# A change to a kernel

A Trainium2 kernel in raw Bass. Each change is traced through the code before it is run; then its result is given, and at the end why.

## The inputs

From the reference program:

~~~python
D_MODEL = 1024
BATCH = 1
SEQ = 256
DEPTH = 1
GRID_W = 64
CTX_LEN = 256
EPS = 1e-6
N_MOD = 6
SGU_WIDTH = 1024
SGU_CHUNK = 128
SGU_GROUPS = 8
SGU_GROUP_DIM = SGU_WIDTH // SGU_GROUPS
GLA_HEADS = 4
GLA_KEY_DIM = D_MODEL // 2
GLA_VAL_DIM = D_MODEL
GLA_HEAD_K = GLA_KEY_DIM // GLA_HEADS
GLA_HEAD_V = GLA_VAL_DIM // GLA_HEADS
GLA_RANK = 16
GLA_GATE_NORMALIZER = 16.0
GLA_CHUNK = 64
D_FF = 2816
CONV_K = 3
IN_SPLITS = (SGU_WIDTH, SGU_WIDTH, GLA_KEY_DIM, GLA_VAL_DIM, D_MODEL, D_MODEL, GLA_KEY_DIM, GLA_VAL_DIM, 2 * GLA_RANK)
D_IN = sum(IN_SPLITS)
OFF_KVG = sum(IN_SPLITS[:6])
DEPTH_2 = 2
N_MIXERS = 2
N_META = 16
GDN_HEADS = 8
GDN_HEAD_DIM = 128
GDN_WIDTH = GDN_HEADS * GDN_HEAD_DIM
GDN_CONV = 4
CHUNK = 64
META_PAD = (-N_META) % CHUNK
SC_WIDTH = D_MODEL
SC_CONV = 3
FFN_CONV = 3
N_LAYERS_A = (DEPTH_2 + 1) // 2
N_LAYERS_B = DEPTH_2 // 2
ALPHA = (2.0 * DEPTH_2) ** 0.25
BETA_INIT = (8.0 * DEPTH_2) ** -0.25
LN_EPS = 1e-5
RMS_EPS = 1e-6
L2_EPS = 1e-6
def setup_inputs(seed=0):
    out = dict(first_inputs(seed))
    for name, value in second_inputs(seed + 1).items():
        if name != "x":
            out[name + "_2"] = value
    return out
def setup_inputs(seed=0):
    import zlib
    import numpy as np
    out = dict(_drawn_inputs(seed))
    spreads = {}
    factors = {'c_ctx': 3.712,
     'b_ada': 4.296,
     'sgu_ln_g': 7.745,
     'sgu_ln_b': 64.0,
     'sgu_b': 3.903,
     'gla_b2': 8.0,
     'gla_norm_g': 4.202,
     'ffn_conv_b': 8.0,
     'a_norm_2': 22.965}
    for name, (base, spread) in spreads.items():
        noise = np.random.default_rng([zlib.crc32(name.encode()), seed]).standard_normal(out[name].shape)
        drawn = base * np.exp(spread * noise) if base else spread * noise
        out[name] = __import__('jax').numpy.asarray(drawn.astype(out[name].dtype))
    for name, factor in factors.items():
        out[name] = (out[name] * factor).astype(out[name].dtype)
    return out
~~~

## The kernel

This version passes the check below. Parts that the changes do not touch are left out, as marked.

~~~python
from contextlib import ExitStack
import numpy as np
import concourse.bass as bass
from concourse import mybir
F32 = mybir.dt.float32
F32R = mybir.dt.float32r
I32 = mybir.dt.int32
ALU = mybir.AluOpType
ACT = mybir.ActivationFunctionType
ds = bass.ds
P = 128
D = 1024
KD = D // P
N1 = 256
META = 16
N2 = META + N1
FF = 2816
KF = FF // P
HG, DK, DV = 4, 128, 256
RANK = 16
GC = 64
# ... lines 22 to 24 left out
SLOTS = 4
UB = 8
# ... lines 27 to 32 left out
PV = {}
PV_N = 0
for _name, _n in PV_PARTS:
    PV[_name] = PV_N
    PV_N += _n
LINEARS = [("w_k", 4, 4), ("w_q", 4, 4), ("w_v", 8, 8), ("w_vs", 8, 8), ("w_u", 8, 8), ("w_r", 8, 8),
# ... lines 39 to 49 left out
TILES_OF = {n: t for n, t, _ in LINEARS}
# ... lines 51 to 55 left out
def bass_two_blocks(nc, a, out):
    ctx = ExitStack()
    with ctx:
# ... lines 59 to 70 left out
        w_hi = sb("w_hi", [P, SLOTS, UB, P], F32R)
        w_lo = sb("w_lo", [P, SLOTS, UB, P], F32R)
# ... lines 73 to 75 left out
        ident = sb("ident", [P, P])
        averages = sb("averages", [P, 4, P])
        over_d, over_dv, over_dh, ones = (averages[:, i] for i in range(4))
# ... lines 79 to 81 left out
        pv = sb("pv", [P, PV_N])
        mod = sb("mod", [P, 2, 48])
# ... lines 84 to 87 left out
        gain = sb("gain", [P, 3, KD])
        eps6 = sb("eps6", [P, 2])
        part_sum = sb("part_sum", [P, N2])
# ... lines 91 to 98 left out
        rstd = sb("rstd", [P, 2 * N1])
# ... lines 100 to 102 left out
        sq = sb("sq", [P, KD, N2])
# ... lines 104 to 118 left out
        ADA_RING = [0, 1, 2, 3, 0, 1, 2, 3, 0, 1, 4, 0, 1, 0, 1, 1]
# ... lines 120 to 161 left out
        u_hi = at("u_hi", [P, KD, N2], arena + 8704, F32R)
        u_lo = at("u_lo", [P, KD, N2], arena + 17408, F32R)
# ... lines 164 to 192 left out
        a3_hi = at("a3_hi", [P, KD, N2], arena + 17408, F32R)
        a3_lo = at("a3_lo", [P, KD, N2], area_a + 17408, F32R)
# ... lines 195 to 211 left out
        banks = [ctx.enter_context(nc.psum_tensor(f"bank{i}", [P, 512], F32)) for i in range(8)]
        def sems(names):
            return [sem(n) for n in names.split()]
        landed = [sem(f"landed{i}") for i in range(SLOTS)]
        hi_ready, lo_ready, unit_used, banks_free = sems("hi_ready lo_ready unit_used banks_free")
        first_in, small_in, w2_in, c_in, ctx_in, x_in, wlr_in = sems("first_in small_in w2_in c_in ctx_in x_in wlr_in")
        sgu_in, h_in, gdn_in, fills = sems("sgu_in h_in gdn_in fills")
        ada_in = sems("ada_in0 ada_in1")
        row_in = sems("row_in0 row_in1 row_in2 row_in3 row_in4")
        modrow_ready, mod_flipped = sems("modrow_ready mod_flipped")
        ada_done, mod_taken, gain_ready, row_used, csil_ready, masks_ready = sems(
            "ada_done mod_taken gain_ready row_used csil_ready masks_ready")
# ... lines 224 to 230 stand in the diff
        w2_ready, w2_split, wlr_ready, wlr_rest, lr_hi, sc_clear = sems("w2_ready w2_split wlr_ready wlr_rest lr_hi sc_clear")
        lr_done, lr_ready, z_done, t_ready, log_ready, decay_ready = sems(
            "lr_done lr_ready z_done t_ready log_ready decay_ready")
        vs_var, vs_std, vn_ready, sgu_done, mixed, gated = sems("vs_var vs_std vn_ready sgu_done mixed gated")
        diff_ready, exps_ready, kd_ready, ks_ready, qk_ready = sems("diff_ready exps_ready kd_ready ks_ready qk_ready")
        kt_done, kt_ready, sc_done, sc_ready, o_done, o_taken, up_done, st0_ready, st1_ready = sems(
            "kt_done kt_ready sc_done sc_ready o_done o_taken up_done st0_ready st1_ready")
        osq_ready, oms_done, ostd_ready, o_gated, ob_ready, merged = sems(
            "osq_ready oms_done ostd_ready o_gated ob_ready merged")
        w2_clear, z_abs = sems("w2_clear z_abs")
        centre_done, conv_seq, act_done, glu_done, g_rounded, g_ready = sems(
            "centre_done conv_seq act_done glu_done g_rounded g_ready")
        p_used, u_seq = sems("p_used u_seq")
        conv_evac, conv4_seq, conv4_act, wba_clear = sems("conv_evac conv4_seq conv4_act wba_clear")
        ba_done, abs_ready, log1p_ready, gcum_ready, rows_ready, toks_ready = sems(
            "ba_done abs_ready log1p_ready gcum_ready rows_ready toks_ready")
        ksq_ready, rk_ready, klen_ready, q_eps_ready = sems("ksq_ready rk_ready klen_ready q_eps_ready")
        dd_ready, dd_exp, uu_filled, mt_scaled, mt_ready = sems("dd_ready dd_exp uu_filled mt_scaled mt_ready")
        wt_ready, vnew_ready, s2_ready = sems("wt_ready vnew_ready s2_ready")
        onorm_sq, inv_ms, factor_ready, on_copied = sems("onorm_sq inv_ms factor_ready on_copied")
        og01_ready, og01_hi, og2_ready = sems("og01_ready og01_hi og2_ready")
        stage_done = sem("stage_done")
        taken = {b: sem(f"bank{b}_taken") for b in (0, 1, 4, 5, 6, 7)}
        out_ready, stored = sems("out_ready stored")
        RMS_CTX, RMS_X, RMS_F, RMS_END, LN0 = 0, 1, 2, 3, 4
        LN_SUMS = 18
        S_X, S_GU, S_O, S_MERGED, S_F, S_H, S_ON, S_LN0, S_LN1, S_U, S_LN2 = range(11)
        whole = (a_hi, a_lo)
        whole2 = (a2_hi, a2_lo)
        half0 = (a_hi[:, :, 0:N1], a_lo[:, :, 0:N1])
# ... lines 261 to 297 left out
        BANKS = dict(STAGES)
# ... lines 299 to 315 left out
        def _(sp):
# ... lines 317 to 339 left out
            def ada_rows(p):
                ring = ADA_RING[p]
                if ring in ADA_RING[:p]:
                    last = max(i for i in range(p) if ADA_RING[i] == ring)
# ... lines 344 to 347 left out
            for name, parts in STREAMS:
# ... lines 349 to 371 left out
                first = 0
                if u0 == 0:
# ... lines 374 to 405 left out
                    with sp.Fori(6, 8) as it:
                        for s in range(SLOTS):
                            sp.wait_ge(lo_ready, it * 4 + (s - 3))
# ... lines 409 to 415 left out
                    first = 9
# ... lines 417 to 419 left out
                for it0, it1, moved in pieces:
                    if it0 < it1:
                        with sp.Fori(it0, it1) as it:
                            for s in range(SLOTS):
                                sp.wait_ge(lo_ready, it * 4 + (u0 + s - 3))
# ... lines 425 to 431 left out
        def _(pool):
            pool.memset(eps6[:, 0:1], 1e-6).then_inc(fills, 1)
            pool.memset(eps6[:, 1:2], 1e-5).then_inc(fills, 1)
            pool.sem_inc(banks_free, SLOTS)
            pool.sem_inc(u_seq, 2)
            pool.sem_inc(p_used, 2)
            def remainders(u0, u1):
                with pool.Fori(u0 // 4, u1 // 4) as it:
                    for s in range(SLOTS):
                        pool.wait_ge(hi_ready, it * 4 + (s + 1))
                        pool.tensor_tensor(w_lo[:, s], w_raw[:, s], w_hi[:, s].bitcast(F32), ALU.subtract) \
                            .then_inc(lo_ready, 1)
            ahead = UNIT0["up1"] + SLOTS
            remainders(0, ahead)
            def centre(i):
                pool.wait_ge(mean_out, i - LN0 + 1)
                for k in range(4, KD):
                    pool.tensor_tensor(h[:, k], h[:, k], part_sum[:], ALU.subtract).then_inc(cent_pool, 1)
            centre(LN0)
            for i, behind in ((1, "b_cx"), (2, "up2")):
                end = UNIT0[behind] + SLOTS
                remainders(ahead, end)
                centre(LN0 + i)
                ahead = end
            remainders(ahead, UNITS)
            centre(LN0 + 3)
        @block.tensor
        def _(pe):
            mm = nc.tensor.matmul
            def three(dst, pairs):
                n = 0
                last = 3 * len(pairs) - 1
                for (wh, wl), (xh, xl) in pairs:
                    for w_, x_ in ((wh, xh), (wh, xl), (wl, xh)):
# ... lines 466 to 473 stand in the diff
                    m = 0
                    for k in range(KD):
                        if s == 0 and split is not None:
                            pe.wait_ge(split_ready, 8 * split + k + 1)
# ... lines 478 to 485 stand in the diff
                        tile(t // SLOTS, t % SLOTS)
                    return
                with pe.Fori(*(its or (0, TILES_OF[name] // 4))) as it:
                    for s in range(SLOTS):
# ... lines 490 to 500 stand in the diff
                    ins.then_inc(unit_used, 1)
                def pair_of_tiles(pair, p, early=False):
                    conv, val = banks_of(p)
                    s = 2 * (p % 2)
# ... lines 505 to 520 stand in the diff
                u0, t0 = UNIT0[name], TILE0[name]
                def two(it, s):
                    pe.wait_ge(lo_ready, it * 4 + (u0 + s + 2))
                    pe.wait_ge(banks_free, it * 4 + (t0 + s + 2))
                    for t in range(tiles):
                        dst = banks[s + t * 2 // tiles][:, 256 * (t % (tiles // 2)):][:, 0:256] \
# ... lines 527 to 529 left out
                        for k in range(KD):
                            wh, wl = w_hi[:, s:s + 2, k], w_lo[:, s:s + 2, k]
# ... lines 532 to 534 left out
                    ins.then_inc(unit_used, 2)
                if pair is not None:
# ... lines 537 to 541 left out
            def down(i, n, its=(0, 2)):
                name = f"down{i}"
                u0, t0 = UNIT0[name], TILE0[name]
                with pe.Fori(*its) as it:
                    for j in range(4):
                        pe.wait_ge(banks_free, it * 4 + (t0 + j + 1))
                        m = 0
                        for b, (k0, kn) in enumerate(DOWN_SPLIT):
                            s = (3 * j + b) % 4
                            pe.wait_ge(lo_ready, it * 12 + (u0 + 3 * j + b + 1))
                            for k in range(kn):
                                if j == 0:
                                    pe.wait_ge(g_ready, KF * i + k0 + k + 1)
                                for w_, x_ in ((w_hi, g_hi), (w_hi, g_lo), (w_lo, g_hi)):
# ... lines 556 to 558 left out
                            ins.then_inc(unit_used, 1)
            def rms(i):
                pe.wait_ge(part_seq, 9 * (i - RMS_F) + 9)
                mm(banks[5][:, 0:N1], over_d, part_sum[:, 0:N1], start=True, stop=False)
                for t in (3, 7):
                    pe.wait_ge(sq_ready, 8 * i + t + 1)
# ... lines 565 to 581 stand in the diff
            ins.then_inc(warm, 1)
            pe.wait_ge(csil_ready, 1)
            for j in range(5):
                if j < 4:
                    pe.wait_ge(ada_in[j % 2], 16 * (j // 2) + 16)
# ... lines 587 to 591 left out
                if j >= 1:
# ... lines 593 to 595 left out
                    for i in range(4):
                        ins = nc.tensor.transpose(banks[2 + (j - 1) % 2][:, 2 * i:2 * i + 2],
                                                  modrow[:, (j - 1) % 2, i * P:(i + 1) * P], ident[0:2, 0:2])
                    ins.then_inc(mod_flipped, 1)
                if j < 2:
                    pe.wait_ge(sum_ready, j + 1)
                    pe.wait_ge(warm, 1)
                    mm(banks[4 + j][:, 0:N1], over_d, (sq, sqx)[j][:, 0, 0:N1], start=True, stop=True).then_inc(ms_ready, 1)
# ... lines 604 to 666 left out
            def outputs():
# ... lines 668 to 671 left out
                for b in range(4):
                    for k in (b, b + 4):
                        hh, half = divmod(k, 2)
                        col = k * P
# ... lines 676 to 715 left out
            lin("w_u", N1, half0, tiles=(0, 2))
            keys(1, (2, 3))
            lin("w_u", N1, half0, tiles=(2, 4))
            states(1)
            lin("w_u", N1, half0, tiles=(4, 8))
            lin("w_r", N1, half0, tiles=(0, 4))
            spatial()
            lin("w_r", N1, half0, tiles=(4, 8))
            outputs()
            lin("w_ga", N1, half0)
            output_squares()
            lin("w_gb", N1, half0)
            lin("w_br_a", N1, half1, S_GU)
# ... lines 729 to 734 stand in the diff
            def claim(name):
                for b in BANKS[name]:
                    if TURN[name, b]:
                        pe.wait_ge(taken[b], TURN[name, b])
            def read_out(name):
                for b in BANKS[name]:
                    pe.wait_ge(taken[b], TURN[name, b] + 1)
            def a_in(first, last):
                lin("a_in", N2, whole2, tiles=(first, last))
# ... lines 744 to 785 left out
            def y(c, lv):
# ... lines 787 to 791 left out
                _, dst = heads_in(name, cn // 2, cn)[0]
# ... lines 793 to 799 left out
            def ty(c, lv):
# ... lines 801 to 805 left out
                _, dst = heads_in(name, cn // 2, cn)[0]
# ... lines 807 to 884 left out
            def ba(k):
                ins = mm(banks[5][0:40, 0:N2], wba[:, k], h[:, k], start=(k == 0), stop=(k == KD - 1))
                if k == KD - 1:
                    ins.then_inc(stage_done, 1)
            pe.wait_ge(gdn_in, 112)
            for lv in range(1, LOG2P):
# ... lines 891 to 900 stand in the diff
            broadcast_g(1)
            a_in(5, 6)
            broadcast_g(2)
            a_in(6, 7)
            broadcast_g(0)
            a_in(7, 10)
# ... lines 907 to 909 left out
            a_in(10, 11)
# ... lines 911 to 914 left out
            a_in(11, 12)
# ... lines 916 to 1014 left out
            a_in(29, 30)
# ... lines 1016 to 1022 left out
            pe.wait_ge(banks_free, TILE0["a_in"] + 29 + 5)
            factors("nbC", range(6, 8), 0, N01)
            pe.wait_ge(onorm_sq, 5)
            head_rows("ho2", osq2, 0, P, P)
            a_in(30, 31)
            pe.wait_ge(factor_ready, 2)
            pe.wait_ge(on_copied, 2)
# ... lines 1030 to 1036 stand in the diff
            up(1, N2, whole2, S_LN0)
            down(1, N2, (0, 1))
# ... lines 1039 to 1047 stand in the diff
            up(2, N2, whole2, S_LN2)
            down(2, N2, (0, 1))
            first_mean(LN0 + 3)
            down(2, N2, (1, 2))
            ln_norm(LN0 + 3, "down2")
        @block.scalar
        def _(act):
            act_n = [0]
            def link(ins):
                act_n[0] += 1
                ins.then_inc(act_seq, 1)
                act.wait_ge(act_seq, act_n[0])
            def fn(out_, in_, f, **kw):
                return nc.scalar.activation(out_, in_, f, **kw)
            def round_unit(u, s):
                act.wait_ge(landed[s], u * 4 + 16 - 4 * s)
                fn(w_hi[:, s], w_raw[:, s], ACT.Copy).then_inc(hi_ready, 1)
            def lin(name, evac, its=None, after=None):
                u0 = UNIT0[name]
                with act.Fori(*(its or (0, TILES_OF[name] // 4))) as it:
                    for s in range(SLOTS):
                        act.wait_ge(unit_used, it * 4 + (u0 + s + 1))
                        if evac is not None:
                            evac(it * 4 + s, s)
                        round_unit(it * 4 + (u0 + s + 4), s)
                        if after is not None:
                            after(it * 4 + s)
            def down(i, after, its=(0, 2)):
                u0 = UNIT0[f"down{i}"]
                with act.Fori(*its) as it:
                    for j in range(4):
                        for b in range(3):
                            n = 3 * j + b
                            act.wait_ge(unit_used, it * 12 + (u0 + n + 1))
# ... lines 1082 to 1084 left out
            def down_end(i, after):
                u0 = UNIT0[f"down{i}"]
                for n in range(12, 24):
                    act.wait_ge(unit_used, u0 + n + 1)
# ... lines 1089 to 1092 left out
            def split(i, dst, src, ready, count, shift=None):
                for k in range(KD):
# ... lines 1095 to 1099 left out
                    ins.then_inc(split_hi, 1)
            def column(name, i):
                return pv[:, PV[name] + i:PV[name] + i + 1]
            def square_after(name):
                def after(t):
                    act.wait_ge(banks_free, t + (TILE0[name] + 5))
                    fn(sq[:, ds(t, 1), 0:N1], x[:, ds(t, 1)], ACT.Square).then_inc(sq_ready, 1)
                return after
            def root(i, n, e):
                act.wait_ge(ms_ready, i + 1)
                c0, bank = (N1, 4) if i == RMS_CTX else (0, 5)
                fn(rstd[:, c0:c0 + n], banks[bank][:, 0:n], ACT.Sqrt, bias=eps6[:, e:e + 1]).then_inc(std_ready, 1)
# ... lines 1112 to 1123 left out
            def modulated(j):
                for k in (2 * j, 2 * j + 1):
                    act.wait_ge(gain_ready, j + 1)
                    for jj, src in enumerate((xr, ctxt)):
                        ins = fn(a_hi[:, k, jj * N1:(jj + 1) * N1], src[:, k], ACT.Identity, scale=gain[:, jj, k:k + 1],
                                 bias=mod[:, jj, k:k + 1])
# ... lines 1130 to 1188 left out
            def powers(d):
# ... lines 1190 to 1192 left out
                last = flat[:, :, :, GC - 1] if d == 0 else flat[:, :, :, 0]
# ... lines 1194 to 1251 left out
            for b in range(2):
                act.wait_ge(oms_done, b + 1)
                fn(orstd[:, 2 * b:2 * b + 2], banks[b][:, :].rearrange("p (h t) -> p h t", h=2), ACT.Sqrt,
                   bias=eps6[:, 0:1]).then_inc(ostd_ready, 1)
# ... lines 1256 to 1320 left out
            u0, t0 = UNIT0["a_in"], TILE0["a_in"]
# ... lines 1322 to 1533 left out
            def output_square(name, i, dst, cols):
                act.wait_ge(stage_done, DONE[name])
                heads, src = heads_in(name, cols, P)[i]
                fn(dst[:, heads], src, ACT.Square).then_inc(onorm_sq, 1)
# ... lines 1538 to 1548 left out
            def norm_root(j, bank, tk):
                act.wait_ge(inv_ms, j + 1)
                fn(tok[:, 5, tk], banks[bank][0:HN, 0:tk.stop - tk.start], ACT.Sqrt).then_inc(taken[bank], 1)
                act.wait_ge(taken[bank], TURN[("ho01", "ho2")[j], bank] + 1)
# ... lines 1553 to 1561 left out
            def round_late(name, heads, ready):
# ... lines 1563 to 1566 left out
                fn(a3_hi[:, heads, N01:], src, ACT.Copy, scale=a_norm).then_inc(split_hi, n)
# ... lines 1568 to 1584 left out
            nc.scalar.preload_act_table(ACT.Sqrt)
            def square_shifted(i):
                for k in range(4):
                    act.wait_ge(cent_ready, 8 * (i - LN0) + k + 1)
                    fn(sq[:, k], h[:, k], ACT.Square).then_inc(sq_ready, 1)
            def square_h(name):
                def after(t):
                    act.wait_ge(banks_free, t + (TILE0[name] + 5))
# ... lines 1593 to 1603 stand in the diff
            deviation(LN0)
# ... lines 1605 to 1610 stand in the diff
            deviation(LN0 + 1)
            split(S_LN1, a2_hi, h, normed, 24, lambda k: column("ln_ffn_b", k))
            u0 = UNIT0["b_cx"]
            with act.Fori(0, 4) as it:
                for s in range(SLOTS):
                    act.wait_ge(unit_used, it * 4 + (u0 + s + 1))
                    act.wait_ge(p_used, it * 2 + (s // 2 + 1))
                    fn((abuf if s % 2 == 0 else vbuf)[:, s // 2], banks[s][:, 0:N2], ACT.Copy).then_inc(banks_free, 1)
                    round_unit(it * 4 + (u0 + s + 4), s)
# ... lines 1620 to 1625 stand in the diff
            square_shifted(LN0 + 2)
            lin("b_out", None, (1, 2), square_h("b_out"))
            deviation(LN0 + 2)
# ... lines 1629 to 1634 stand in the diff
            deviation(LN0 + 3)
            for k in range(KD):
                act.wait_ge(normed, 40 + k + 1)
                ins = fn(h[:, k], h[:, k], ACT.Identity, bias=column("ln_ffn_b", 8 + k))
                if k % 2:
                    ins.then_inc(out_ready, 1)
        @block.vector
        def _(dve):
            v = nc.vector
            dve_n = [0]
            def link(ins):
                dve_n[0] += 1
                ins.then_inc(dve_seq, 1)
                dve.wait_ge(dve_seq, dve_n[0])
            def lanes(ap, k):
                return ap.unsqueeze(1).broadcast_to([ap.shape[0], k, ap.shape[-1]])
            def col(name, i):
                return pv[:, PV[name] + i:PV[name] + i + 1]
            def remainder(i, k, ops, src, shift=None):
                dve.wait_ge(split_hi, k + (8 * i + 1))
                tile = ds(k, 1)
                hi, lo = ops[0][:, tile].bitcast(F32), ops[1][:, tile]
                if shift is None:
                    ins = v.tensor_tensor(lo, src, hi, ALU.subtract)
                else:
                    ins = v.scalar_tensor_tensor(lo, src, shift, hi, ALU.add, ALU.subtract)
                ins.then_inc(split_ready, 1)
# ... lines 1662 to 1671 stand in the diff
            def sum_squares(i, squares):
                for k in range(1, KD):
                    dve.wait_ge(sq_ready, 8 * i + k + 1)
                    if k > 1:
                        dve.wait_ge(sum_seq, 6 * i + k - 1)
                    ins = v.tensor_tensor(squares[:, 0], squares[:, 0], squares[:, k], ALU.add)
                    ins.then_inc(sum_seq if k < KD - 1 else sum_ready, 1)
            def one_over(i, c):
                dve.wait_ge(std_ready, i + 1)
                link(v.reciprocal(c, c))
            r_ctx, r_x = rstd[:, N1:2 * N1], rstd[:, 0:N1]
            sum_squares(RMS_CTX, sq[:, :, 0:N1])
# ... lines 1684 to 1713 left out
            v.tensor_tensor(wlr_lo[:], wlr[:], wlr_hi[:].bitcast(F32), ALU.subtract).then_inc(wlr_rest, 1)
# ... lines 1715 to 1724 left out
            mid, last = slice(2 * RANK, 4 * RANK), slice(4 * RANK, 6 * RANK)
            dve.wait_ge(lr_hi, 1)
            v.tensor_tensor(lrs[mid], banks[6][mid, :], lrs[mid].bitcast(F32), ALU.subtract).then_inc(lr_ready, 1)
            dve.wait_ge(w2_ready, 1)
            v.tensor_tensor(w2s[last], w2[last], w2s[last].bitcast(F32), ALU.subtract).then_inc(w2_split, 1)
# ... lines 1730 to 1732 left out
            for i in range(2 * HG):
                d, hh = divmod(i, HG)
                dve.wait_ge(z_abs, i + 1)
                v.tensor_scalar(la[:, d, hh], banks[4 + i % 4][:, :], col("gla_b2", i), None, ALU.add).then_inc(t_ready, 1)
# ... lines 1737 to 1749 left out
            def differences(d):
                flat = ebuf[:, d].rearrange("p h (c t) -> p (h c) t", t=GC)
                last = (flat[:, :, GC - 1:GC] if d == 0 else flat[:, :, 0:1]).broadcast_to([P, HG * 8, GC])
# ... lines 1753 to 1841 left out
            for b in range(4):
                dve.wait_ge(sgu_done, b + 1)
                bias = rows[:, 2].rearrange("p (k t) -> p k t", k=8)[:, b::4].unsqueeze(2).broadcast_to([P, 2, 2, P])
# ... lines 1845 to 1864 left out
            def begin_sum():
                v.memset(part_sum[:], 0.0).then_inc(part_seq, 1)
            def add_to_sum(q, t, s, src):
                if s < 3:
                    dve.wait_ge(part_seq, t + (9 * q + 1))
                    part = part_sum[:, 0:src.shape[-1]].unsqueeze(1)
                    v.tensor_tensor(part, part, src, ALU.add).then_inc(part_seq, 2 if s == 2 else 1)
            def lin(name, take):
                u0 = UNIT0[name]
                with dve.Fori(0, TILES_OF[name] // 4) as it:
                    for s in range(SLOTS):
                        dve.wait_ge(unit_used, it * 4 + (u0 + s + 1))
                        take(it * 4 + s, s)
            def down(name, take):
                u0 = UNIT0[name]
                with dve.Fori(0, 2) as it:
                    for j in range(4):
                        dve.wait_ge(unit_used, it * 12 + (u0 + 3 * j + 3))
                        take(it * 4 + j, j)
            for k in range(KD):
                dve.wait_ge(split_hi, 8 * S_O + k + 1)
                v.scalar_tensor_tensor(half0[1][:, k], pair_bank(k), col("gla_norm_g", k), half0[0][:, k].bitcast(F32),
                                       ALU.mult, ALU.subtract).then_inc(split_ready, 1)
            dve.wait_ge(split_ready, 8 * S_O + 8)
            u0 = UNIT0["w_br_a"]
            for t in range(KD):
                dve.wait_ge(unit_used, u0 + t + 1)
                v.tensor_tensor(pair_bank(t), banks[t % SLOTS][:, 0:N1], ga[:, t], ALU.mult).then_inc(banks_free, 1)
            u0, t0 = UNIT0["w_br_b"], TILE0["w_br_b"]
            for t in range(KD + 1):
                if t < KD:
                    dve.wait_ge(unit_used, u0 + t + 1)
                    v.tensor_tensor(gb[:, t], banks[t % SLOTS][:, 0:N1], gb[:, t], ALU.mult).then_inc(banks_free, 1)
                if t:
                    dve.wait_ge(split_hi, 8 * S_MERGED + t)
                    v.tensor_tensor(half1[1][:, t - 1], pair_bank(t - 1), half1[0][:, t - 1].bitcast(F32), ALU.subtract) \
                        .then_inc(split_ready, 1)
                if t < KD:
                    dve.wait_ge(banks_free, t0 + t + 5)
                    v.tensor_tensor(pair_bank(t), gb[:, t], pair_bank(t), ALU.add).then_inc(merged, 1)
            def residual(i, name, j):
                def take(t, s):
                    v.scalar_tensor_tensor(x[:, ds(t, 1)], banks[s][:, 0:N1].unsqueeze(1), mod[:, 0, ds(t + j * KD, 1)],
                                           x[:, ds(t, 1)], ALU.mult, ALU.add).then_inc(banks_free, 1)
                    if s < 3:
                        dve.wait_ge(sq_ready, t + (8 * i + 1))
                        add_to_sum(i - RMS_F, t, s, sq[:, ds(t, 1), 0:N1])
                begin_sum()
                return take
# ... lines 1914 to 1920 stand in the diff
                def tap(m, pair, p):
                    w, to, frm = taps[m]
                    dst = to(cbuf[:, p % 4, 0:n])
                    v.scalar_tensor_tensor(dst, frm(banks[banks_of(p)[0]][:, 0:n]), pv[:, ds(pair + w, 1)], dst,
                                           ALU.mult, ALU.add).then_inc(conv_seq, 1)
                def glu(pair, p):
                    dve.wait_ge(act_done, pair + (j0 + 1))
                    val = banks[banks_of(p)[1]][:, 0:n]
                    v.tensor_tensor(val, gbuf[:, p % 2, 0:n], val, ALU.mult).then_inc(glu_done, 1)
                def rest(pair, p):
                    dve.wait_ge(g_rounded, pair + (j0 + 1))
                    jj = ds(pair, 1)
                    v.tensor_tensor(g_lo[:, jj, 0:n], banks[banks_of(p)[1]][:, 0:n].unsqueeze(1),
                                    g_hi[:, jj, 0:n].bitcast(F32), ALU.subtract).then_inc(g_ready, 1)
# ... lines 1935 to 1967 left out
            def image_tap(dy, dx):
# ... lines 1969 to 1972 left out
                    return ap.rearrange("p (y x) -> p y x", x=w)[:, y0 + sy:y1 + sy, x0 + sx:x1 + sx]
                return (PV["conv1_w"] + (3 * dy + dx) * KF, lambda ap: view(ap, 0, 0),
                        lambda ap: view(ap, dy - 1, dx - 1))
            ffn(0, N1, [image_tap(dy, dx) for dy in range(3) for dx in range(3) if (dy, dx) != (1, 1)])
            hx = h[:, :, META:]
# ... lines 1978 to 1984 stand in the diff
            def region(p):
                return ((kr, qr, vr)[p // HN])[:, p % HN]
            def taps(*ps):
                for p in ps:
                    dve.wait_ge(conv_evac, p + 1)
                    if p == 24:
                        break
                    for m in range(3):
                        if m:
                            dve.wait_ge(conv4_seq, 2 * p + m)
                        w = PV["a_conv"] + 24 * m + A_ORDER[p]
                        dst = region(p)[:, 3 - m:N2]
                        v.scalar_tensor_tensor(dst, banks[p % SLOTS][:, 0:N2 - 3 + m], pv[:, w:w + 1], dst,
# ... lines 1998 to 2057 left out
            def masked(c, lv):
                cn = CHUNKS[c][1]
                _, src, free = staged(f"y{c}.{lv}", cn // 2, cn)[0]
# ... lines 2061 to 2065 left out
            def added(c, lv):
                cn = CHUNKS[c][1]
                _, src, free = staged(f"ty{c}.{lv}", cn // 2, cn)[0]
# ... lines 2069 to 2237 left out
            def factor(j, name, tk):
                dve.wait_ge(stage_done, DONE[name])
                bank = banks[BANKS[name][0]][0:HN, 0:tk.stop - tk.start]
                link(v.scalar_tensor_tensor(bank, bank, 1 / P, tok[:, 9, tk], ALU.mult, ALU.add))
                v.reciprocal(bank, bank).then_inc(inv_ms, 1)
# ... lines 2243 to 2259 left out
            def gate_z(src, heads, tk, ready):
                dve.wait_ge(banks_free, t0 + 24 + heads.stop - 1 + 5)
# ... lines 2262 to 2290 left out
            dve.wait_ge(split_hi, 8 * S_ON + 4)
            rest(a4, slice(0, 4), t2).then_inc(split_ready, 4)
            dve.wait_ge(split_hi, 8 * S_ON + 7)
            rest(b4[:, 0:3], slice(4, 7), t2).then_inc(split_ready, 3)
            gate_z(both[:, 1:2], slice(7, 8), t01, og01_ready)
            gate_z(b4[:, 3:4], slice(7, 8), t2, og2_ready)
            dve.wait_ge(og01_hi, 4)
            rest(both[:, 1:2], slice(7, 8), t01).then_inc(taken[1], 1)
            dve.wait_ge(split_hi, 8 * S_ON + 8)
# ... lines 2300 to 2314 stand in the diff
                dve.wait_ge(mean_ready, 2 * j + 1)
                for k in range(KD):
# ... lines 2317 to 2357 stand in the diff
            ffn(1, N2, [causal(conv2 + KF, 1), causal(conv2, 2)])
            add_to_h(LN0 + 1, "down1", 3)
            ln(LN0 + 1, S_LN1, "ln_ffn_g", "ln_ffn_b", 0)
            t0 = TILE0["b_cx"]
            with dve.Fori(0, 4) as it:
                for p in range(2):
                    dve.wait_ge(banks_free, it * 4 + (t0 + 2 * p + 6))
                    dve.wait_ge(u_seq, it * 6 + (p + 1))
                    v.tensor_tensor(pbuf[:, p], abuf[:, p], vbuf[:, p], ALU.mult).then_inc(p_used, 1)
                for m, shift in enumerate((0, 1, 2)):
                    for p in range(2):
                        w = pv[:, ds(it * 2 + (PV["b_conv"] + 8 * (2 - shift) + p), 1)]
                        dst = ucv[:, ds(it * 2 + p, 1), shift:N2]
                        src = pbuf[:, p:p + 1, 0:N2 - shift]
# ... lines 2372 to 2399 left out
def _layout(i):
# ... lines 2401 to 2404 left out
    tiles = {"w_u": 8, "w_vs": 8, "w_q": 4, "w_r": 8, "w_ga": 8, "w_gb": 8, "w_k": 4, "w_v": 8}
# ... lines 2406 to 2410 left out
    a_in = f(i["a_w_in_2"])[0]
# ... lines 2412 to 2469 left out
~~~

## The check

Each version is built for the chip and then run in the instruction-level simulator with its race detector on. The run must end, and the outputs must be finite and agree with the reference within bounds. A version can fail by a data race, a semaphore race, a deadlock, NaN or inf, wrong values, a read of memory that it has not written, or a refusal by the build. The simulator fills memory that was never written with NaN and refuses most reads of bytes that still belong to an earlier tile.

## Change 1, to the kernel above

~~~diff
--- before.py
+++ after.py
@@ -224,7 +224,7 @@
         full_ready, xr_ready = sems("full_ready xr_ready")
         act_seq, dve_seq = sems("act_seq dve_seq")
         part_seq, sum_seq, sum_ready, warm, sq_seq, var_ready, mean_sq = sems("part_seq sum_seq sum_ready warm sq_seq var_ready mean_sq")
-        mean_out, cent_pool = sems("mean_out cent_pool")
+        mean_out, cent_pool, mean_twice, shifted = sems("mean_out cent_pool mean_twice shifted")
         sq_ready, ms_ready, std_ready, mean_ready, cent_ready, normed = sems(
             "sq_ready ms_ready std_ready mean_ready cent_ready normed")
         split_hi, split_ready = sems("split_hi split_ready")
@@ -466,8 +466,34 @@
                         ins = mm(dst, w_, x_, start=(n == 0), stop=(n == last))
                         n += 1
                 return ins
-            def lin(name, n, ops, split=None, its=None, tiles=None, beside=None):
+            def begin(n, ops, split, tiles, beside=None):
+                for k in range(KD):
+                    pe.wait_ge(split_hi, 8 * split + k + 1)
+                    for s in range(tiles):
+                        mm(banks[s][:, 0:n], w_hi[:, s, k], ops[0][:, k, 0:n], start=(k == 0), stop=False)
+                        mm(banks[s][:, 0:n], w_lo[:, s, k], ops[0][:, k, 0:n], start=False, stop=False)
+                    pe.wait_ge(split_ready, 8 * split + k + 1)
+                    for s in range(tiles):
+                        ins = mm(banks[s][:, 0:n], w_hi[:, s, k], ops[1][:, k, 0:n], start=False, stop=(k == KD - 1))
+                        if k == KD - 1:
+                            ins.then_inc(unit_used, 1)
+                    if beside is not None:
+                        beside(k)
+            def fill(n):
+                for _ in range(n):
+                    mm(banks[3][:, 0:P], ident[:], ident[:], start=True, stop=True)
+            def lin(name, n, ops, split=None, its=None, tiles=None, beside=None, together=0):
                 u0, t0 = UNIT0[name], TILE0[name]
+                if together:
+                    pe.wait_ge(lo_ready, u0 + together)
+                    pe.wait_ge(banks_free, t0 + together)
+                    begin(n, ops, split, together, beside)
+                    last = tiles[1] if tiles else SLOTS
+                    if together < last:
+                        lin(name, n, ops, tiles=(together, last))
+                    if not tiles and its is None:
+                        lin(name, n, ops, its=(1, TILES_OF[name] // 4))
+                    return
                 def tile(it, s):
                     pe.wait_ge(lo_ready, it * 4 + (u0 + s + 1))
                     pe.wait_ge(banks_free, it * 4 + (t0 + s + 1))
@@ -478,8 +504,6 @@
                         for w_, x_ in ((w_hi, ops[0]), (w_hi, ops[1]), (w_lo, ops[0])):
                             ins = mm(banks[s][:, 0:n], w_[:, s, k], x_[:, k, 0:n], start=(m == 0), stop=(m == 3 * KD - 1))
                             m += 1
-                        if s == 0 and beside is not None:
-                            beside(k)
                     ins.then_inc(unit_used, 1)
                 if tiles:
                     for t in range(*tiles):
@@ -490,11 +514,9 @@
                         tile(it, s)
             def up(i, n, ops, split):
                 u0, t0 = UNIT0[f"up{i}"], TILE0[f"up{i}"]
-                def tile(bank, s, first):
+                def tile(bank, s):
                     m = 0
                     for k in range(KD):
-                        if first:
-                            pe.wait_ge(split_ready, 8 * split + k + 1)
                         for w_, x_ in ((w_hi, ops[0]), (w_hi, ops[1]), (w_lo, ops[0])):
                             ins = mm(banks[bank][:, 0:n], w_[:, s, k], x_[:, k, 0:n], start=(m == 0), stop=(m == 3 * KD - 1))
                             m += 1
@@ -505,16 +527,18 @@
                     pe.wait_ge(lo_ready, pair * 2 + (u0 + 1))
                     if not early:
                         pe.wait_ge(conv_seq, convolved(i, pair - 4))
-                    elif p < 2:
-                        pe.wait_ge(banks_free, t0 + s + 1)
-                    tile(conv, s, p == 0)
+                    tile(conv, s)
                     pe.wait_ge(lo_ready, pair * 2 + (u0 + 2))
                     if not early:
                         pe.wait_ge(g_ready, pair + (KF * i - 3))
-                    elif p < 2:
-                        pe.wait_ge(banks_free, t0 + s + 2)
-                    tile(val, s + 1, False)
-                for p in range(4):
+                    tile(val, s + 1)
+                pe.wait_ge(lo_ready, u0 + 3)
+                pe.wait_ge(banks_free, t0 + 3)
+                begin(n, ops, split, 3)
+                pe.wait_ge(lo_ready, u0 + 4)
+                pe.wait_ge(banks_free, t0 + 4)
+                tile(3, 3)
+                for p in range(2, 4):
                     pair_of_tiles(p, p, True)
                 pairs(pe, 4, KF, pair_of_tiles)
             def lin_tokens(name, tiles, pair=None):
@@ -565,17 +589,21 @@
                     ins = mm(banks[5][:, 0:N1], over_d, sq[:, t, 0:N1], start=False, stop=(t == 7))
                 ins.then_inc(ms_ready, 1)
             def first_mean(i):
-                pe.wait_ge(part_seq, LN_SUMS + 7 * (i - LN0) + 1)
+                pe.wait_ge(part_seq, LN_SUMS + 2 * (i - LN0) + 1)
                 mm(banks[4][:, 0:N2], over_d, part_sum[:], start=True, stop=True).then_inc(mean_ready, 1)
             def ln_norm(i, name):
-                pe.wait_ge(part_seq, LN_SUMS + 7 * (i - LN0) + 7)
-                mm(banks[4][:, 0:N2], over_d, part_sum[:], start=True, stop=False)
-                pe.wait_ge(sq_seq, 6 * (i - LN0) + 6)
+                pe.wait_ge(part_seq, LN_SUMS + 2 * (i - LN0) + 2)
+                for b in (4, 6):
+                    mm(banks[b][:, 0:N2], over_d, part_sum[:], start=True, stop=False)
+                pe.wait_ge(sq_seq, i - LN0 + 1)
                 mm(banks[5][:, 0:N2], over_d, sq[:, 0], start=True, stop=False)
                 pe.wait_ge(banks_free, TILE0[name] + 7 + 5)
-                mm(banks[4][:, 0:N2], over_d, h[:, 7], start=False, stop=True).then_inc(mean_ready, 1)
+                for b, done in ((4, mean_ready), (6, mean_twice)):
+                    mm(banks[b][:, 0:N2], over_d, h[:, 7], start=False, stop=True).then_inc(done, 1)
                 pe.wait_ge(sq_ready, 8 * i + 8)
                 mm(banks[5][:, 0:N2], over_d, sq[:, 7], start=False, stop=True).then_inc(ms_ready, 1)
+                if i < LN0 + 3:
+                    fill(12)
             pe.wait_ge(first_in, 64)
             for _ in range(16):
                 ins = mm(banks[5][:, 0:P], ident[:], ident[:], start=True, stop=True)
@@ -729,6 +757,7 @@
             lin("w_br_b", N1, half0, S_O)
             lin("w_o", N1, half1, S_MERGED)
             rms(RMS_F)
+            fill(12)
             up(0, N1, half0, S_F)
             down(0, N1)
             rms(RMS_END)
@@ -891,10 +920,9 @@
                 ins = nc.tensor.transpose(banks[4 if lv <= 4 else 7][:, (lv - 1) % 4 * P:((lv - 1) % 4 + 1) * P],
                                           levels[:, lv], ident[:])
             ins.then_inc(stage_done, 1)
-            for _ in range(12):
-                mm(banks[6][:, 0:P], ident[:], ident[:], start=True, stop=True)
-            lin("a_in", N2, whole2, S_H, tiles=(0, 1), beside=ba)
-            a_in(1, 5)
+            fill(12)
+            lin("a_in", N2, whole2, S_H, tiles=(0, 2), beside=ba, together=2)
+            a_in(2, 5)
             pe.wait_ge(rows_ready, 1)
             token_rows(7, (1, 2))
             mm(banks[7][:, 64:64 + HN], ones[0:HN], glsp[:], start=True, stop=True).then_inc(stage_done, 1)
@@ -1030,7 +1058,7 @@
             factors("nb2A", range(4), N01, N2)
             factors("nb2B", range(4, 8), N01, N2)
             a_in(31, 32)
-            lin("a_out", N2, (a3_hi, a3_lo), S_ON, its=(0, 1))
+            lin("a_out", N2, (a3_hi, a3_lo), S_ON, its=(0, 1), together=3)
             first_mean(LN0)
             lin("a_out", N2, (a3_hi, a3_lo), its=(1, 2))
             ln_norm(LN0, "a_out")
@@ -1039,9 +1067,9 @@
             first_mean(LN0 + 1)
             down(1, N2, (1, 2))
             ln_norm(LN0 + 1, "down1")
-            lin("b_cx", N2, whole2, S_LN1)
+            lin("b_cx", N2, whole2, S_LN1, together=3)
             lin("b_b", N2, whole2)
-            lin("b_out", N2, (u_hi, u_lo), S_U, its=(0, 1))
+            lin("b_out", N2, (u_hi, u_lo), S_U, its=(0, 1), together=3)
             first_mean(LN0 + 2)
             lin("b_out", N2, (u_hi, u_lo), its=(1, 2))
             ln_norm(LN0 + 2, "b_out")
@@ -1593,11 +1621,15 @@
                     fn(sq[:, ds(t, 1)], h[:, ds(t, 1)], ACT.Square).then_inc(sq_ready, 1)
                 return after
             def deviation(i):
-                act.wait_ge(mean_ready, 2 * (i - LN0) + 2)
-                fn(rstd[:, 0:N2], banks[4][:, 0:N2], ACT.Square).then_inc(mean_sq, 1)
-                fn(part_sum[:], banks[4][:, 0:N2], ACT.Copy).then_inc(mean_out, 1)
+                act.wait_ge(mean_twice, i - LN0 + 1)
+                fn(rstd[:, 0:N2], banks[6][:, 0:N2], ACT.Square).then_inc(mean_sq, 1)
+                fn(part_sum[:], banks[6][:, 0:N2], ACT.Copy).then_inc(mean_out, 1)
                 act.wait_ge(var_ready, i - LN0 + 1)
-                fn(rstd[:, 0:N2], rstd[:, 0:N2], ACT.Sqrt, bias=eps6[:, 1:2]).then_inc(std_ready, 1)
+                fn(banks[7][:, 0:N2], banks[5][:, 0:N2], ACT.Sqrt).then_inc(std_ready, 1)
+            def shift(split, name, first, t):
+                act.wait_ge(split_ready, 8 * split + 8)
+                fn(h[:, ds(t, 1)], h[:, ds(t, 1)], ACT.Identity, bias=pv[:, ds(t + (PV[name] + first), 1)]) \
+                    .then_inc(shifted, 1)
             lin("a_out", None, (0, 1))
             square_shifted(LN0)
             lin("a_out", None, (1, 2), square_h("a_out"))
@@ -1605,6 +1637,8 @@
             split(S_LN0, a2_hi, h, normed, 16, lambda k: column("ln_mix_b", k))
             ffn(1, N2, ACT.Silu, PV["conv2_w"] + 2 * KF, None)
             nc.scalar.preload_act_table(ACT.Sqrt)
+            for t in range(KD):
+                shift(S_LN0, "ln_mix_b", 0, t)
             down(1, None, (0, 1))
             square_shifted(LN0 + 1)
             down(1, square_h("down1"), (1, 2))
@@ -1620,6 +1654,7 @@
             def round_u(t):
                 act.wait_ge(banks_free, t + (TILE0["b_b"] + 5))
                 fn(u_hi[:, ds(t, 1)], ucv[:, ds(t, 1)], ACT.Copy).then_inc(split_hi, 1)
+                shift(S_LN1, "ln_ffn_b", 0, t)
             lin("b_b", None, after=round_u)
             nc.scalar.preload_act_table(ACT.Sqrt)
             lin("b_out", None, (0, 1))
@@ -1629,6 +1664,8 @@
             split(S_LN2, a2_hi, h, normed, 32, lambda k: column("ln_mix_b", 8 + k))
             ffn(2, N2, ACT.Silu, PV["conv2_w"] + 5 * KF, None)
             nc.scalar.preload_act_table(ACT.Sqrt)
+            for t in range(KD):
+                shift(S_LN2, "ln_mix_b", 8, t)
             down(2, None, (0, 1))
             square_shifted(LN0 + 3)
             down_end(2, square_h("down2"))
@@ -1662,10 +1699,10 @@
             def inverse(i, n):
                 dve.wait_ge(std_ready, i + 1)
                 link(v.reciprocal(rstd[:, 0:n], rstd[:, 0:n]))
-            def normalise(i, y, n, ops, of, shift, gain, src):
+            def normalise(i, y, n, ops, of, shift, gain, src, by):
                 for k in range(KD + 1):
                     if k < KD:
-                        v.scalar_tensor_tensor(y[:, k], src[:, k], gain(k), rstd[:, 0:n], ALU.mult, ALU.mult) \
+                        v.scalar_tensor_tensor(y[:, k], src[:, k], gain(k), by, ALU.mult, ALU.mult) \
                             .then_inc(normed, 1)
                     if k:
                         remainder(i, k - 1, ops, of[:, k - 1:k], shift and shift(k - 1))
@@ -1914,7 +1951,7 @@
             hx = h[:, :, 0:N1]
             lin("w_o", residual(RMS_F, "w_o", 2))
             inverse(RMS_F, N1)
-            normalise(S_F, hx, N1, half0, hx, lambda k: mod[:, 0, 24 + k:25 + k], lambda k: gain[:, 2, k:k + 1], x)
+            normalise(S_F, hx, N1, half0, hx, lambda k: mod[:, 0, 24 + k:25 + k], lambda k: gain[:, 2, k:k + 1], x, rstd[:, 0:N1])
             v.memset(wba[:], 0.0).then_inc(wba_clear, 1)
             def ffn(i, n, taps):
                 j0, half = KF * i, len(taps) // 2
@@ -1978,7 +2015,7 @@
             down("down0", residual(RMS_END, "down0", 5))
             inverse(RMS_END, N1)
             dve.wait_ge(h_in, 16)
-            normalise(S_H, hx, N1, whole2, h, None, lambda k: col("final_g", k), x)
+            normalise(S_H, hx, N1, whole2, h, None, lambda k: col("final_g", k), x, rstd[:, 0:N1])
             def causal(w, shift, n=N2):
                 return (w, lambda ap: ap[:, shift:n], lambda ap: ap[:, 0:n - shift])
             t0 = TILE0["a_in"]
@@ -2300,15 +2337,18 @@
             rest(b4[:, 3:4], slice(7, 8), t2).then_inc(split_ready, 1)
             def add_to_h(i, name, units):
                 j, u0, t0 = i - LN0, UNIT0[name], TILE0[name]
-                first, q = LN_SUMS + 7 * j, banks[4][:, 0:N2]
+                q, h_sum, sq_sum = (banks[b][:, 0:N2] for b in (4, 6, 7))
                 def add(t):
                     dve.wait_ge(unit_used, u0 + units * (t + 1))
                     v.scalar_tensor_tensor(h[:, t], h[:, t], ALPHA, banks[t % SLOTS][:, 0:N2], ALU.mult, ALU.add) \
                         .then_inc(banks_free, 1)
+                if j:
+                    dve.wait_ge(shifted, 8 * j)
                 add(0)
                 add(1)
                 dve.wait_ge(banks_free, t0 + 1 + 5)
-                v.tensor_tensor(part_sum[:], h[:, 0], h[:, 1], ALU.add).then_inc(part_seq, 1)
+                link(v.tensor_copy(h_sum, h[:, 0]))
+                v.tensor_tensor(part_sum[:], h_sum, h[:, 1], ALU.add).then_inc(part_seq, 1)
                 add(2)
                 add(3)
                 dve.wait_ge(banks_free, t0 + 3 + 5)
@@ -2317,41 +2357,54 @@
                     v.scalar_tensor_tensor(h[:, k], q, -4.0 if k < 4 else -4.0 / ALPHA, h[:, k], ALU.mult, ALU.add) \
                         .then_inc(cent_ready, 1)
                 dve.wait_ge(cent_ready, 8 * j + 8)
-                v.tensor_tensor(part_sum[:], h[:, 0], h[:, 1], ALU.add).then_inc(part_seq, 1)
-                for t in range(2, 8):
-                    dve.wait_ge(sq_ready, 8 * i + t)
-                    if t > 2:
-                        dve.wait_ge(sq_seq, 6 * j + t - 2)
-                    v.tensor_tensor(sq[:, 0], sq[:, 0], sq[:, t - 1], ALU.add).then_inc(sq_seq, 1)
-                    if t >= 4:
-                        add(t)
+                def add_tile(t):
+                    link(v.tensor_tensor(h_sum, h_sum, h[:, t], ALU.add))
+                def add_square(t):
+                    dve.wait_ge(sq_ready, 8 * i + t + 1)
+                    link(v.tensor_tensor(sq_sum, sq_sum, sq[:, t], ALU.add))
+                link(v.tensor_copy(h_sum, h[:, 0]))
+                dve.wait_ge(sq_ready, 8 * i + 1)
+                link(v.tensor_copy(sq_sum, sq[:, 0]))
+                for t in range(1, 4):
+                    add_tile(t)
+                    add_square(t)
+                for t in range(4, 8):
+                    add(t)
+                    if t > 4:
+                        if t < 7:
+                            add_square(t - 1)
+                        else:
+                            dve.wait_ge(sq_ready, 8 * i + 7)
+                            v.tensor_tensor(sq[:, 0], sq_sum, sq[:, 6], ALU.add).then_inc(sq_seq, 1)
                     if t < 7:
                         dve.wait_ge(banks_free, t0 + t + 5)
-                        dve.wait_ge(part_seq, first + t)
-                        v.tensor_tensor(part_sum[:], part_sum[:], h[:, t], ALU.add).then_inc(part_seq, 1)
+                    if t < 6:
+                        add_tile(t)
+                    elif t == 6:
+                        v.tensor_tensor(part_sum[:], h_sum, h[:, 6], ALU.add).then_inc(part_seq, 1)
             def ln(i, split, gains, shifts, first):
                 j = i - LN0
+                mean, var, inv_std = (banks[b][:, 0:N2] for b in (4, 5, 7))
+                dve.wait_ge(mean_ready, 2 * j + 2)
+                v.tensor_tensor(h[:, 0], h[:, 0], mean, ALU.subtract)
+                dve.wait_ge(mean_sq, j + 1)
                 dve.wait_ge(ms_ready, i + 1)
-                dve.wait_ge(mean_sq, j + 1)
-                v.tensor_tensor(rstd[:, 0:N2], banks[5][:, 0:N2], rstd[:, 0:N2], ALU.subtract).then_inc(var_ready, 1)
-                dve.wait_ge(mean_out, j + 1)
-                for k in range(4):
-                    ins = v.tensor_tensor(h[:, k], h[:, k], part_sum[:], ALU.subtract)
+                link(v.scalar_tensor_tensor(var, var, 1e-5, rstd[:, 0:N2], ALU.add, ALU.subtract))
+                v.reciprocal(var, var).then_inc(var_ready, 1)
+                for k in range(1, 4):
+                    ins = v.tensor_tensor(h[:, k], h[:, k], mean, ALU.subtract)
                 link(ins)
-                inverse(i, N2)
                 def gained(k):
                     if k >= 4:
                         dve.wait_ge(cent_pool, 4 * j + k - 3)
                     return col(gains, first + k)
+                dve.wait_ge(std_ready, i + 1)
                 if split is None:
                     for k in range(KD):
-                        v.scalar_tensor_tensor(h[:, k], h[:, k], gained(k), rstd[:, 0:N2], ALU.mult, ALU.mult) \
+                        v.scalar_tensor_tensor(h[:, k], h[:, k], gained(k), inv_std, ALU.mult, ALU.mult) \
                             .then_inc(normed, 1)
                     return
-                normalise(split, h, N2, whole2, h, lambda k: col(shifts, first + k), gained, h)
-                for k in range(KD):
-                    ins = v.tensor_scalar(h[:, k], h[:, k], col(shifts, first + k), None, ALU.add)
-                link(ins)
+                normalise(split, h, N2, whole2, h, lambda k: col(shifts, first + k), gained, h, inv_std)
             add_to_h(LN0, "a_out", 1)
             ln(LN0, S_LN0, "ln_mix_g", "ln_mix_b", 0)
             conv2 = PV["conv2_w"]
~~~

### Trace

1. Hunks in order.
 - Semaphores `mean_twice` and `shifted` are added.
 - New `begin(...)` opens banks 0..tiles-1 together, k outermost. New `fill(n)` writes `banks[3]`. `lin` gains `together`.
 - `up` uses `begin(...,3)`, then `tile(3, 3)`. The `first` waits go.
 - `first_mean`/`ln_norm`: `part_seq` now takes 2 per norm and `sq_seq` 1. The mean goes to banks 4 and 6, and `fill(12)` is added.
 - `fill(12)` is added after `rms(RMS_F)`. The a_in filler moves from bank 6 to bank 3, and a_in tiles 0 and 1 run together.
 - a_out, b_cx and b_out get `together=3`.
 - ACT: `deviation` reads bank 6 and writes the root to bank 7. `shift` adds the bias to `h` and increments `shifted`.
 - DVE: `normalise` takes `by`. `add_to_h` keeps sums in banks 6 and 7. `ln` uses banks 4, 5 and 7.

2. Counts. Is `part_seq` consistent? With j = 0, DVE increments once after tiles 0 and 1 (LN_SUMS+1) and once at t=6 (LN_SUMS+2). PE waits for 2j+1 and 2j+2, so 19 and 20; j=3 gives 25 and 26. `sq_seq` is j+1 and is incremented once at t=7. `mean_ready` is incremented by `first_mean` and by bank 4's last matmul: 2j+1, 2j+2. `mean_twice` is j+1. `shifted` gets 8 per split, and add_to_h waits for 8, 16, 24 at j=1, 2, 3: S_LN0 gives 8, S_LN1 (8 calls in `round_u`) gives 16, S_LN2 gives 24. These agree.

3. Operand legality. The Trainium skill's PSUM page allows a VectorE instruction one PSUM tensor input. `v.tensor_tensor(part_sum[:], h_sum, h[:, 1], ALU.add)` has one. `scalar_tensor_tensor(var, var, 1e-5, rstd...)` has one, the scaled h with `inv_std` has one, and `sq_sum, sq[:, t]` has one. Every write there is fp32. 272 columns fit a 512-column bank.

4. Arithmetic of the norm. Old: sqrt(E[x²]-mean²+eps), then the reciprocal. New: var+1e-5-mean², reciprocal in bank 5, then Sqrt into bank 7, giving 1/std. Pool still subtracts `part_sum` for k≥4, and DVE subtracts `mean` for k=0..3. Is the read of h[0] before `link` ordered? The later link follows k=3 on the same queue, and k=0 precedes linked instructions. The values match.

5. Do the new bank 6 and 7 sums collide with PE? PE writes bank 6 only after `part_seq` 2j+2, which completes the last read of h_sum. ACT writes bank 7 after `var_ready`. DVE reached that through `ms_ready`, and PE gave `ms_ready` after `sq_seq`, so the last sq_sum read is complete. No collision.

6. Can `up`'s early pairs 2 and 3 overwrite banks 4..7 while `inv_std` is being read? `begin` ends its k loop after `split_ready` 8*split+8. That remainder follows `split_hi` for k=7, which follows `normed` for k=7, the last reader of bank 7. ACT's bank 6 copy gives `mean_out`, Pool waits for it, and `gained` waits for `cent_pool`. Pairs 2 and 3 are ordered behind these.

7. Does `fill` hit a bank 3 that is still read? In `ln_norm` it follows `banks_free` TILE0+12, tile 7's release. After `rms(RMS_F)`, `sq_ready` for t=7 follows ACT's wait for that same release. Before a_in the same holds for down0's last tile through rms(RMS_END). The later real tile starts with start=True in the same PE order. Closed.

8. `begin` in its accumulation: per bank, k=0 opens with start=True and later products use False, with 24 products. Stop is on the last w_hi*lo. Each group has its own bank, so no `first_mm` clears another. `unit_used` goes up once for each of `tiles`, in order. Fine.

9. `begin` touches banks 1 and 2 at k=0, whereas the old loop touched bank 1 only after all of tile 0. Who last used banks 0..2 before each call? For b_cx, b_out and up, only linear tiles and the ffn, released through `banks_free` or `g_ready`. For a_out there are stages too: `taken = {b: ... for b in (0, 1, 4, 5, 6, 7)}` lists banks 0 and 1 as stage banks. PE has `pe.wait_ge(banks_free, TILE0["a_in"] + 29 + 5)` just before `factors("nbC", range(6, 8), 0, N01)`. Tile 29 of a_in lies in bank 29 % 4 = 1, so nbC takes bank 1 with heads 6 and 7. DVE reads it as `both`: `rest(both[:, 1:2], slice(7, 8), t01).then_inc(taken[1], 1)`, whose semaphore is bank 1's. The `both` and STAGES definitions are left out, but these three lines agree.

10. When is that read, against a_out's first write of bank 1? The DVE order is: wait `split_hi` 8*S_ON+4, rest(a4); wait +7, rest(b4[0:3]); gate_z(both[:, 1:2]); gate_z(b4[:, 3:4]); wait `og01_hi` 4; rest(both[:, 1:2]); wait +8; last rest, `split_ready` to 8*S_ON+8.
 Old PE: tile 0 (bank 0) waits `split_ready` up to 8*S_ON+8, so bank 1's first matmul comes after both reads. The removed order carried the protection.
 New PE: `lo_ready` u0+3, `banks_free` t0+3 (a_in tile releases only), then `split_hi` 8*S_ON+1, and at once `mm(banks[1], ..., start=(k == 0))`. `split_hi` jumps by n when ACT rounds heads 0..3, while DVE still has gate_z and rest on `both` to do.

11. Could an earlier PE wait cover it? The `taken[1]` increment comes after DVE's waits for the later `split_hi` counts, which need nb2A and nb2B. So no claim inside those `factors` calls could wait for it without deadlock. After them stand only `a_in(31, 32)` and the a_out `lin`, neither of which waits for `taken[1]`. The weights and bank releases order nothing here. The PSUM page says the hardware does not arbitrate between a TensorE write and a VectorE access of one bank and quadrant: it is a collision, and start=True would also overwrite head 7's values.

12. Weighing: the counts, banks 4 to 7, the fills and operand legality hold. The standing fault is a_out's `together=3`: bank 1 is written from k=0 while DVE still reads the nbC product of head 7, and nothing orders the two. The detector would be expected to report this before any value is compared. The residual doubt is the unprinted definition of `both`. Forecast: a data race on PSUM bank 1.

Verdict before the run: it fails with a data race (chance of passing: 17 in 100).

### Result

The version failed with a data race.

~~~text
PsumBankConflict: PSUM bank conflict (core 0): PE WRITE(bank1) and the earlier DVE READ(bank1) both use PSUM bank 1, partitions 0-31, and nothing orders them: the earlier instruction is DVE instruction #821 and engine PE is only synchronized with DVE instructions through #820.
Prior Instruction I-13681 : DVE TensorScalarPtr wait:S[og01_hi]>=3 out=[dt.float32r@a3_lo_170_set+1632:[[2176, 128], [1, 144]]] in=[dt.float32@bank1_set:[[512, 128], [1, 144]], dt.float32@pv_59_set+404:[[625, 128], [1, 1]], dt.float32@a3_hi_169_set+1632:[[2176, 128], [1, 144]]] op0=AluOpType.mult reverse0=False op1=AluOpType.subtract reverse1=False apply_transpose=False is_tensor_scalar_addr=False is_scalar_tensor_tensor=True is_tensor_tensor_scan=False negate_second_output=False 
Current Instruction I-5937 :  PE Matmult out=[dt.float32@bank1_set:[[512, 128], [1, 272]]] in=[dt.float32r@a3_hi_169_set:[[2176, 128], [1, 272]], dt.float32r@w_hi_50_set+1024:[[4096, 128], [1, 128]]] start_tensor_calc=True stop_tensor_calc=False tile_size=(128, 128) tile_position=(0, 0) 
~~~

## Trying a fix

Steps 9 to 11 found this; the DVE READ, #821 on bank1, is head 6's half (a3_hi+1632 is 6*272), earlier than step 10's head 7. The repair needs PE to await nbC's release of taken[1] after the factors, before a_out; waiting for split_ready +8 would waste together=3.

~~~diff
--- before.py
+++ after.py
@@ -1059,4 +1059,5 @@
             factors("nb2B", range(4, 8), N01, N2)
             a_in(31, 32)
+            pe.wait_ge(taken[1], TURN["nbC", 1] + 1)
             lin("a_out", N2, (a3_hi, a3_lo), S_ON, its=(0, 1), together=3)
             first_mean(LN0)
~~~

The release rides on head 7's rest, behind the reads of a4, b4[0:3] and likely head 6 on the DVE queue, so bank 1 is free when a_out opens it. The release needs only PE work already issued, the factors and `a_in(31, 32)`, so no deadlock is expected. Risks are the unprinted TURN entry for nbC and a later fault in banks 4 to 7 that this race hid. The printed counts favour a pass. Chance of passing: 77 in 100.

The patched version passed the check.

The run confirms that the release of `taken[1]` orders the matmuls behind the reads; it was not run on a chip. The `TURN` entry was guessed from left-out lines. The patch cures the fault but over-orders: banks 0 and 2 wait too, and seven heads' `split_ready` counts precede the release, so most of a_out's early start is given up. Moving the wait to just before bank 1's first matmul in `begin` would still be safe, but it would let only bank 0's two matmuls of k=0 go ahead, because TensorE issues its matmuls in program order.

## Why change 1 failed

The deciding rule comes from the message, and the Trainium skill's PSUM page supports it: a TensorE write and a VectorE read of one bank and quadrant are not arbitrated. Before the change, all of tile 0 in bank 0, with its `split_ready` waits up to 8*6+8 = 56, stood ahead of bank 1's first matmul. An overlap on a chip raises an error and corrupts the read, and a matmul that lands first overwrites the operand (not run).

The trace in hindsight. Steps 9 to 11 decided it: bank 1 still holds the nbC product while `begin` needs only the first `split_hi`.

Steps 10 to 12 argue from the printed head 7 read, which was equally unordered with the matmul. The head 6 instruction itself stands in left-out lines. The claim that `both` lies in bank 1 rested on left-out definitions, and the message bears it out for head 6. Banks 4 to 7, the fills and the counts of steps 2 to 8 raised nothing when the patched version passed.

To carry over. When a matmul loop is changed from one output bank at a time to several banks per k, check for every call site which engine last reads or writes each bank after the first, and whether the waits that now stand ahead of that bank's first matmul, rather than the first tile's later ones, cover that access.
